# A change to a kernel

A Trainium2 kernel in Tile for eight cores. Each change is traced through the code before it is run; then its result is given, and at the end why.

## The inputs

From the reference program:

~~~python
D_MODEL = 1024
BATCH = 1
SEQ = 256
DEPTH = 1
HEAD_DIM = 64
N_DIFF_HEADS = D_MODEL // HEAD_DIM // 2
DIFF_QK_DIM = HEAD_DIM // 2
N_DIL_HEADS = D_MODEL // HEAD_DIM // 2
N_HEADS_TOTAL = N_DIFF_HEADS + N_DIL_HEADS
MIX_WIDTH = N_HEADS_TOTAL * HEAD_DIM
DIL_PATTERNS = ((128, 1), (512, 4), (2048, 16))
Q_BLOCK = 128
N_EXPERTS = 32
TOP_K = 4
D_FF = D_MODEL
SWIGLU_LIMIT = 7.0
SWIGLU_ALPHA = 1.702
MOE_BLOCK = 256
NORM_EPS = 1e-5
DIFF_Q_COLS = N_DIFF_HEADS * 2 * DIFF_QK_DIM
DIFF_K_COLS = N_DIFF_HEADS * 2 * DIFF_QK_DIM
DIFF_V_COLS = N_DIFF_HEADS * HEAD_DIM
DIL_Q_COLS = N_DIL_HEADS * HEAD_DIM
DIL_K_COLS = N_DIL_HEADS * HEAD_DIM
DIL_V_COLS = N_DIL_HEADS * HEAD_DIM
IN_COLS = DIFF_Q_COLS + DIFF_K_COLS + DIFF_V_COLS + DIL_Q_COLS + DIL_K_COLS + DIL_V_COLS
kernel_name = "hybrid_diffattn_dilated_moe_block"
_drawn_inputs = setup_float32
def setup_float32(seed: int = 0) -> dict:
    key = jax.random.key(0)
    ks = jax.random.split(key, 18)
    f32 = jnp.float32
    nrm = lambda k, shape, scale: jax.random.normal(k, shape, f32) * scale
    return {
        "x": nrm(ks[0], (BATCH, SEQ, D_MODEL), 1.0),
        "attn_norm_w": 1.0 + nrm(ks[1], (DEPTH, D_MODEL), 0.02),
        "w_in": nrm(ks[2], (DEPTH, D_MODEL, IN_COLS), D_MODEL ** -0.5),
        "diff_lambda_q1": nrm(ks[3], (DEPTH, DIFF_QK_DIM), 0.1),
        "diff_lambda_k1": nrm(ks[4], (DEPTH, DIFF_QK_DIM), 0.1),
        "diff_lambda_q2": nrm(ks[5], (DEPTH, DIFF_QK_DIM), 0.1),
        "diff_lambda_k2": nrm(ks[6], (DEPTH, DIFF_QK_DIM), 0.1),
        "diff_subln_w": 1.0 + nrm(ks[7], (DEPTH, HEAD_DIM), 0.02),
        "w_out": nrm(ks[8], (DEPTH, MIX_WIDTH, D_MODEL), MIX_WIDTH ** -0.5),
        "ffn_norm_w": 1.0 + nrm(ks[9], (DEPTH, D_MODEL), 0.02),
        "router_w": nrm(ks[10], (DEPTH, D_MODEL, N_EXPERTS), D_MODEL ** -0.5),
        "router_b": nrm(ks[11], (DEPTH, N_EXPERTS), 0.01),
        "w_gate_up": nrm(ks[12], (DEPTH, N_EXPERTS, D_MODEL, 2 * D_FF), D_MODEL ** -0.5),
        "b_gate_up": nrm(ks[13], (DEPTH, N_EXPERTS, 2 * D_FF), 0.01),
        "w_down": nrm(ks[14], (DEPTH, N_EXPERTS, D_FF, D_MODEL), D_FF ** -0.5),
        "b_down": nrm(ks[15], (DEPTH, N_EXPERTS, D_MODEL), 0.01),
        "final_norm_w": 1.0 + nrm(ks[16], (D_MODEL,), 0.02),
    }
def setup_float32(seed=0):
    import zlib
    import numpy as np
    out = dict(_drawn_inputs(seed))
    spreads = {}
    factors = {'b_gate_up': 8.0, 'b_down': 8.0, 'final_norm_w': 2.858}
    for name, (base, spread) in spreads.items():
        noise = np.random.default_rng([zlib.crc32(name.encode()), seed]).standard_normal(out[name].shape)
        drawn = base * np.exp(spread * noise) if base else spread * noise
        out[name] = __import__('jax').numpy.asarray(drawn.astype(out[name].dtype))
    for name, factor in factors.items():
        out[name] = (out[name] * factor).astype(out[name].dtype)
    return out
def setup_inputs():
    return {k: jnp.asarray(v).astype(jnp.bfloat16) for k, v in setup_float32(0).items()}
~~~

## The kernel

This version passes the check below. Lines that stand in the diff are not repeated here, as marked.

~~~python
import math
import ml_dtypes
import numpy as np
import concourse.bass as bass
import concourse.tile as tile
# ... lines 6 to 11 stand in the diff
SYNC_DEP = mybir.DependencyInfo(mybir.DependencyClass.Sync, mybir.DependencyReason.DATA)
CORES = ("core_a", "core_b", "hbm")
D = 1024
# ... lines 15 to 20 stand in the diff
NEG = -1e30
LAM_INIT = 0.8 - 0.6 * math.exp(0.0)
def input_shard_spec():
    return {
        "w_out": (None, None, CORES),
        "router_w": (None, CORES, None),
        "w_gate_up": (None, CORES, None, None),
        "b_gate_up": (None, CORES, None),
        "w_down": (None, CORES, None, None),
        "b_down": (None, CORES, None),
# ... lines 31 to 255 stand in the diff
            po = PA.tile([128, 256], F32, name="po", tag="ps")
# ... lines 257 to 265 stand in the diff
            nc.vector.tensor_scalar(rwf[:], rw[:], vecT[:, 17:18], None, ALU.mult)
            for i in range(2):
# ... lines 268 to 284 stand in the diff
        lg = M.tile([128, 66], F32, name="lg")
# ... lines 286 to 294 stand in the diff
        ex = M.tile([128, 2, 32], F32, name="ex")
        ge = M.tile([128, 2, 32], F32, name="ge")
        gs = M.tile([128, 2], F32, name="gs")
        rgs = M.tile([128, 2], F32, name="rgs")
        for i in range(2):
            nc.vector.scalar_tensor_tensor(logit[:, i, :], lg3[:, i, 0:32], r2[:, i:i + 1], rb[:], ALU.mult, ALU.add)
            nc.vector.max(out=m8[:, i, :], in_=logit[:, i, :])
        nc.vector.tensor_scalar(negm[:], m8[:, :, 0], -1.0, None, ALU.mult)
        for i in range(2):
            nc.scalar.activation(ex[:, i, :], logit[:, i, :], ACT.Exp, bias=negm[:, i:i + 1])
        for i in range(2):
            nc.vector.scalar_tensor_tensor(ge[:, i, :], logit[:, i, :], m8[:, i, 3:4], ex[:, i, :], ALU.is_ge, ALU.mult, accum_out=gs[:, i:i + 1])
# ... lines 307 to 317 stand in the diff
        sel = M.tile([128, 8, SLOTS], BF16, name="sel")
        selr = M.tile([128, 2, 4 * SLOTS], BF16, name="selr")
        nc.vector.tensor_tensor(sel[:], iota.unsqueeze(1).to_broadcast([128, 8, SLOTS]),
                                posm[:].rearrange("p i j -> p (i j)").unsqueeze(2).to_broadcast([128, 8, SLOTS]), ALU.is_equal)
        for i in range(2):
            nc.vector.tensor_scalar(selr[:, i, :], sel[:, 4 * i:4 * i + 4, :].rearrange("p j s -> p (j s)"), r2[:, i:i + 1], None, ALU.mult)
        xg = M.tile([128, 8, 4 * SLOTS], BF16, name="xg")
        for k in range(8):
            pg = PM.tile([128, 4 * SLOTS], F32, name=f"pg{k}", tag="ps")
            for i in range(2):
                nc.tensor.matmul(pg[:], lhsT=x2all[:, k, i, :], rhs=selr[:, i, :], start=(i == 0), stop=(i == 1))
            if k % 2 == 0:
                nc.vector.tensor_scalar(xg[:, k, :], pg[:], vecT[:, 8 + k:9 + k], None, ALU.mult)
            else:
                nc.scalar.activation(xg[:, k, :], pg[:], ACT.Copy, scale=vecT[:, 8 + k:9 + k])
        gg = M.tile([128, 2, 4], F32, name="gg")
        nc.vector.tensor_mul(gg[:], gl[:], rgs[:].unsqueeze(2).to_broadcast([128, 2, 4]))
        selg = M.tile([128, 8, SLOTS], BF16, name="selg")
        nc.vector.tensor_mul(selg[:], sel[:], gg[:].rearrange("p i j -> p (i j)").unsqueeze(2).to_broadcast([128, 8, SLOTS]))
# ... lines 337 to 359 stand in the diff
            act = M.tile([128, 8, SLOTS], BF16, name=f"act{j}", tag="act")
            fl = lambda t: t[:].rearrange("p f s -> p (f s)")
            nc.vector.tensor_scalar(g[:], fl(pgu[0]), LIMIT, None, ALU.min)
            nc.scalar.activation(sg[:], g[:], ACT.Sigmoid, scale=ALPHA)
            nc.vector.tensor_scalar(u[:], fl(pgu[1]), LIMIT, -LIMIT, ALU.min, ALU.max)
            nc.vector.scalar_tensor_tensor(u[:], u[:], 1.0, g[:], ALU.add, ALU.mult)
# ... lines 366 to 409 stand in the diff
~~~

## The check

Each version is built for the chip and then run in the instruction-level simulator with its race detector on. The run must end, and the outputs must be finite and agree with the reference within bounds. A version can fail by a data race, a semaphore race, a deadlock, NaN or inf, wrong values, a read of memory that it has not written, or a refusal by the build. The simulator fills memory that was never written with NaN and refuses most reads of bytes that still belong to an earlier tile. Tile gives a tile its slot at its first write; tiles of one tag take their slots in the order in which the code first writes them, while other ready work may be reordered; a deadlock over slots is found when the kernel is built.

## Change 1, to the kernel above

~~~diff
--- before.py
+++ after.py
@@ -6,6 +6,7 @@
 from concourse import mybir
 F32 = mybir.dt.float32
 BF16 = mybir.dt.bfloat16
+F16 = mybir.dt.float16
 ACT = mybir.ActivationFunctionType
 ALU = mybir.AluOpType
 AX = mybir.AxisListType
@@ -15,6 +16,7 @@
 T = 256
 NE_LOC = 4
 SLOTS = 64
+NBUF = 15
 EPS = 1e-5
 LIMIT = 7.0
 ALPHA = 1.702
@@ -31,225 +33,207 @@
     }
 def _tables():
     q = np.arange(128)[:, None]
-    dist, causal, lnm = [], [], []
+    slopes = 2.0 ** (-8.0 * np.arange(1, 17) / 16)
+    bias = np.zeros((8, 128, 768 + SLOTS), np.float32)
     for i in range(2):
-        k = np.arange(128 * (i + 1))[None, :]
-        d = (q + 128 * i) - k
+        n, o = 128 * (i + 1), 128 * i
+        d = (q + 128 * i) - np.arange(n)[None, :]
         ok = d >= 0
         m = (ok & (d <= 128)).astype(np.float64) + (ok & (d % 4 == 0)) + (ok & (d % 16 == 0))
-        dist.append(-d)
-        causal.append(np.where(ok, 0.0, NEG))
-        lnm.append(np.where(m > 0, np.log(np.maximum(m, 1)), NEG))
-    bf = ml_dtypes.bfloat16
-    cat = lambda xs: np.concatenate(xs, axis=1)
+        lnm = np.where(m > 0, np.log(np.maximum(m, 1)), 0.0)
+        for c in range(8):
+            bias[c, :, o:o + n] = np.where(ok, -slopes[2 * c] * d, NEG)
+            bias[c, :, 384 + o:384 + o + n] = np.where(m > 0, -slopes[2 * c + 1] * d + lnm, NEG)
+    bias[:, :, 768:] = np.arange(SLOTS, dtype=np.float32) - 512.0
     tri = (np.arange(128)[:, None] < np.arange(128)[None, :]).astype(np.float32)
-    blk = (np.arange(128)[:, None] % 32 == np.arange(128)[None, :] % 32).astype(np.float32)
-    iota = np.broadcast_to(np.arange(SLOTS, dtype=np.float32) - 512.0, (128, SLOTS))
-    cb = np.concatenate([cat(dist), cat(causal), tri, np.ones((128, 128))], axis=1).astype(bf)
-    cf = np.concatenate([cat(lnm), blk, iota], axis=1).astype(np.float32)
-    slopes = 2.0 ** (-8.0 * np.arange(1, 17) / 16)
-    sl = np.stack([slopes[0::2], slopes[1::2]], axis=1).astype(np.float32)
-    own = np.zeros((8, 128, 2, 32), np.float32)
-    for c in range(8):
-        for t in range(32):
-            own[c, (32 * c + t) % 128, (32 * c + t) // 128, t] = 1.0
-    return cb, cf, sl, own.reshape(8, 128, 64).astype(bf)
+    cb = np.concatenate([np.eye(128), tri], axis=1).astype(ml_dtypes.bfloat16)
+    return cb, bias
 def kernel(tc, ins, outs):
     nc = tc.nc
     out = outs[0]
-    cb_np, cf_np, sl_np, own_np = _tables()
-    ident_d = nc.inline_tensor(np.eye(128).astype(ml_dtypes.bfloat16), name="c_ident")
+    cb_np, bias_np = _tables()
     cb_d = nc.inline_tensor(cb_np, name="c_bf")
-    cf_d = nc.inline_tensor(cf_np, name="c_f32")
-    sl_d = nc.inline_tensor(sl_np, name="c_slope")
-    own_d = nc.inline_tensor(own_np, name="c_own")
+    bias_d = nc.inline_tensor(bias_np, name="c_bias")
     pid_sp = nc.sync.partition_id()
     pid_pool = nc.gpsimd.partition_id()
     pid_dve = nc.vector.partition_id()
     from contextlib import ExitStack
     with ExitStack() as st:
         P = st.enter_context(tc.sbuf_pool(name="persist", bufs=1))
-        W = st.enter_context(tc.sbuf_pool(name="weights", bufs=14))
-        mixall = P.tile([128, 8, 256], BF16, name="mixall")
+        W = st.enter_context(tc.sbuf_pool(name="weights", bufs=NBUF))
+        mixall = P.tile([128, 8, 256], F16, name="mixall")
         lgall = P.tile([128, 8, 66], F32, name="lgall")
         x2all = P.tile([128, 8, 2, 128], BF16, name="x2all")
         recv = P.tile([128, 8, 256], BF16, name="recv")
-        every = P.tile([128, 8, 256], BF16, name="every")
+        every = P.tile([128, 8, 260], BF16, name="every")
         cc = st.enter_context(tc.collective(
             replica_groups=[list(range(8))],
             shared_outs=[mixall[:], lgall[:], x2all[:], recv[:], every[:]],
             sems=5,
         ))
-        ident = P.tile([128, 128], BF16, name="ident")
-        cb = P.tile([128, 1024], BF16, name="cb")
-        cf = P.tile([128, 576], F32, name="cf")
-        sl = P.tile([128, 2], F32, name="sl")
-        own = P.tile([128, 2, 32], BF16, name="own")
+        cb = P.tile([128, 256], BF16, name="cb")
+        ones = P.tile([128, 128], BF16, name="ones")
+        half = P.tile([128, 2], F32, name="half")
         vec = P.tile([32, 128], BF16, name="vec")
         vecT = P.tile([128, 32], F32, name="vecT")
-        lamv = P.tile([128, 4, 32], BF16, name="lamv")
-        wo = P.tile([128, 8, 128], BF16, name="wo")
-        xs = P.tile([128, 2, 128], BF16, name="xs")
+        bias = P.tile([128, 768 + SLOTS], F32, name="bias")
         rw = P.tile([128, 32], BF16, name="rw")
         rb = P.tile([128, 32], BF16, name="rb")
-        fnw = P.tile([128, 256], BF16, name="fnw")
+        fnw = P.tile([128, 128], BF16, name="fnw")
         bgu = P.tile([128, 2048], BF16, name="bgu")
         bd = P.tile([128, 1024], BF16, name="bd")
-        rx = P.tile([128, 2], F32, name="rx")
-        dist = cb[:, 0:384]
-        causal = cb[:, 384:768]
-        tri = cb[:, 768:896]
-        ones = cb[:, 896:1024]
-        lnm = cf[:, 0:384]
-        blk = cf[:, 384:512]
-        iota = cf[:, 512:576]
+        x2res = P.tile([128, 2, 128], F32, name="x2res")
+        ident = cb[:, 0:128]
+        tri = cb[:, 128:256]
+        iota = bias[:, 768:768 + SLOTS]
+        def rsqrt_mean(dst, tmp, ssum, n):
+            nc.vector.tensor_scalar(tmp, ssum, 1.0 / n, EPS, ALU.mult, ALU.add)
+            nc.gpsimd.tensor_tensor(dst, tmp, half[:, 0:dst.shape[1]], ALU.pow)
         with tc.sbuf_pool(name="phase_a", bufs=1) as A, tc.psum_pool(name="psum_a", bufs=8) as PA:
             x = [A.tile([128, D], BF16, name=f"x{i}") for i in range(2)]
             wi = A.tile([128, 8, 6, 64], BF16, name="wi")
+            wo = A.tile([128, 8, 128], BF16, name="wo")
             xsrc = ins["x"][0].rearrange("(i p) d -> i p d", p=128)
             nc.sync.dma_start(out=x[0][:], in_=xsrc[0])
-            nc.scalar.dma_start(out=ident[:], in_=ident_d[:, :])
             nc.scalar.dma_start(out=x[1][:], in_=xsrc[1])
+            nc.scalar.dma_start(out=cb[:], in_=cb_d[:, :])
             wsrc = ins["w_in"][0].rearrange("(k p) (s e) -> p k s e", p=128, s=6)
-            for n, s in enumerate((0, 3, 1, 4, 2, 5)):
-                nc.sync.dma_start(out=wi[:, :, n, :], in_=wsrc[:, :, s, bass.ds(pid_sp * 64, 64)])
+            wdma = []
+            for n, s in ((2, 1), (3, 4), (0, 0), (1, 3), (4, 2), (5, 5)):
+                wdma.append(nc.sync.dma_start(out=wi[:, :, n, :], in_=wsrc[:, :, s, bass.ds(pid_sp * 64, 64)]))
             nc.gpsimd.memset(vec[:], 1.0)
+            nc.gpsimd.dma_start(out=bias[:], in_=bias_d[bass.ds(pid_pool, 1), :, :].rearrange("o p f -> p (o f)"))
             nc.gpsimd.dma_start(out=vec[0:8, :], in_=ins["attn_norm_w"][0].rearrange("(k p) -> k p", p=128))
             nc.gpsimd.dma_start(out=vec[8:16, :], in_=ins["ffn_norm_w"][0].rearrange("(k p) -> k p", p=128))
             nc.gpsimd.dma_start(out=vec[16:17, 0:64], in_=ins["diff_subln_w"][:, :])
             nc.gpsimd.dma_start(out=vec[17:18, :], in_=ins["ffn_norm_w"][:, bass.ds(pid_pool * 128, 128)])
-            nc.gpsimd.dma_start(out=cb[:], in_=cb_d[:, :])
-            nc.gpsimd.dma_start(out=cf[:], in_=cf_d[:, :])
-            nc.gpsimd.dma_start(out=sl[:], in_=sl_d[bass.ds(pid_pool, 1), :].partition_broadcast(128))
             for n, nm in enumerate(("q1", "k1", "q2", "k2")):
-                nc.gpsimd.dma_start(out=lamv[:, n, :], in_=ins[f"diff_lambda_{nm}"][0].partition_broadcast(128))
+                nc.gpsimd.dma_start(out=vec[18 + n:19 + n, 0:32], in_=ins[f"diff_lambda_{nm}"][:, :])
             nc.gpsimd.dma_start(out=wo[0:64, :, :], in_=ins["w_out"][0, 0:512, :].rearrange("(h r) n -> r h n", h=8))
             nc.gpsimd.dma_start(out=wo[64:128, :, :], in_=ins["w_out"][0, 512:1024, :].rearrange("(h r) n -> r h n", h=8))
-            nc.gpsimd.dma_start(out=xs[:], in_=ins["x"][0].rearrange("(i p) d -> p i d", p=128)[:, :, bass.ds(pid_pool * 128, 128)])
             nc.gpsimd.dma_start(out=rw[:], in_=ins["router_w"][0])
             nc.gpsimd.dma_start(out=rb[:], in_=ins["router_b"][0].partition_broadcast(128))
-            nc.gpsimd.dma_start(out=own[:], in_=own_d[bass.ds(pid_pool, 1), :, :].rearrange("o p f -> p (o f)"))
-            for q in range(4):
-                nc.gpsimd.dma_start(out=fnw[32 * q:32 * q + 32, :], in_=ins["final_norm_w"][256 * q:256 * q + 256].partition_broadcast(32))
-            for j in range(NE_LOC):
-                nc.gpsimd.dma_start(out=bgu[32 * j:32 * j + 1, :], in_=ins["b_gate_up"][0, j:j + 1, :])
-                nc.gpsimd.dma_start(out=bd[32 * j:32 * j + 1, :], in_=ins["b_down"][0, j:j + 1, :])
-            chunks = []
-            dmas = []
-            def load_chunk(src, shape, nm):
-                t = W.tile(shape, BF16, name=nm, tag="w")
-                d = nc.sync.dma_start(out=t[:], in_=src)
-                if len(dmas) >= 2:
-                    tc.add_manual_dep(d.ins, dmas[-2].ins.name, SYNC_DEP, reason="stream pacing")
+            dmas = [wdma[1], wdma[3]]
+            def load_chunk(src, shape, nm, tile_=None):
+                t = tile_ if tile_ is not None else W.tile([128, 4096], BF16, name=nm, tag="w")
+                v = t[:].rearrange("p (k n) -> p k n", k=shape[1])
+                d = nc.sync.dma_start(out=v, in_=src)
+                tc.add_manual_dep(d.ins, dmas[-2].ins.name, SYNC_DEP, reason="stream pacing")
                 dmas.append(d)
-                return t
+                return v
             wg, wd = [], []
             for j in range(NE_LOC):
                 gsrc = ins["w_gate_up"][0, j].rearrange("(c k p) n -> c p k n", p=128, k=2)
                 wg.append([load_chunk(gsrc[c], [128, 2, 2048], f"wg{j}_{c}") for c in range(4)])
-                dsrc = ins["w_down"][0, j].rearrange("(c k p) n -> c p k n", p=128, k=4)
-                wd.append([load_chunk(dsrc[c], [128, 4, 1024], f"wd{j}_{c}") for c in range(2)])
+                dsrc = ins["w_down"][0, j].rearrange("(k p) (h n) -> h p k n", p=128, h=2)
+                wd.append([load_chunk(dsrc[h], [128, 8, 512], f"wd{j}_{h}") for h in range(2)])
+            onesf = A.tile([32, 128], F32, name="onesf")
+            identh = A.tile([128, 128], F16, name="identh")
+            nc.vector.memset(onesf[:], 1.0)
+            nc.vector.memset(ones[:], 1.0)
+            nc.vector.memset(half[:], -0.5)
+            ssq = A.tile([128, 2], F32, name="ssq")
+            mx = A.tile([128, 2], F32, name="mx")
+            rx = A.tile([128, 2], F32, name="rx")
+            sqs = [A.tile([128, D], BF16, name=f"sqs{i}") for i in range(2)]
+            nc.vector.scalar_tensor_tensor(sqs[0][:], x[0][:], 1.0, x[0][:], ALU.mult, ALU.mult, accum_out=ssq[:, 0:1])
+            nc.scalar.activation(sqs[1][:], x[1][:], ACT.Square, accum_out=ssq[:, 1:2])
+            nc.vector.tensor_copy(identh[:], ident)
+            rsqrt_mean(rx[:], mx[:], ssq[:], D)
+            xs = A.tile([128, 2, 128], BF16, name="xs")
+            xn = [A.tile([128, D], F16, name=f"xn{i}") for i in range(2)]
+            xT = A.tile([128, 8, 256], F16, name="xT")
+            for i in range(2):
+                nc.vector.tensor_scalar(xn[i][:], x[i][:], rx[:, i:i + 1], None, ALU.mult)
+                nc.gpsimd.tensor_copy(xs[:, i, :], x[i][:, bass.ds(pid_pool * 128, 128)])
             pv = PA.tile([128, 32], BF16, name="pv", tag="ps")
             nc.tensor.transpose(pv[:], vec[:], ident[0:32, 0:32])
             nc.vector.tensor_copy(vecT[:], pv[:])
-            anw = lambda k: vecT[:, k:k + 1]
-            lam = A.tile([128, 4], F32, name="lam")
-            lscr = A.tile([128, 2, 32], F32, name="lscr")
-            nc.vector.tensor_mul(lscr[:], lamv[:].rearrange("p (a b) f -> p a b f", b=2)[:, :, 0, :], lamv[:].rearrange("p (a b) f -> p a b f", b=2)[:, :, 1, :])
-            nc.vector.tensor_reduce(out=lam[:, 0:2], in_=lscr[:], op=ALU.add, axis=AX.X)
-            nc.scalar.activation(lam[:, 2:4], lam[:, 0:2], ACT.Exp)
+            for i in range(2):
+                px = PA.tile([128, 8, 128], F16, name=f"px{i}", tag="ps")
+                for k in range(8):
+                    nc.tensor.transpose(px[:, k, :], xn[i][:, 128 * k:128 * k + 128], identh[:])
+                nc.vector.tensor_mul(xT[:, 0:5, 128 * i:128 * i + 128], px[:, 0:5, :], vecT[:, 0:5].unsqueeze(2).to_broadcast([128, 5, 128]))
+                for k in range(5, 8):
+                    nc.scalar.activation(xT[:, k, 128 * i:128 * i + 128], px[:, k, :], ACT.Copy, scale=vecT[:, k:k + 1])
+            lam = A.tile([128, 2], F32, name="lam")
+            lprod = A.tile([32, 2], F32, name="lprod")
+            lrow = vecT[0:32, 18:22].rearrange("p (a b) -> p a b", b=2)
+            nc.vector.tensor_mul(lprod[:], lrow[:, :, 0], lrow[:, :, 1])
+            plam = PA.tile([128, 2], F32, name="plam", tag="ps")
+            nc.tensor.matmul(plam[:], lhsT=onesf[:], rhs=lprod[:], start=True, stop=True)
+            nc.scalar.activation(lam[:], plam[:], ACT.Exp)
             neglam = A.tile([128, 1], F32, name="neglam")
-            nc.vector.scalar_tensor_tensor(neglam[:], lam[:, 3:4], -LAM_INIT, lam[:, 2:3], ALU.add, ALU.subtract)
-            bdiff = A.tile([128, 384], F32, name="bdiff")
-            bdil = A.tile([128, 384], F32, name="bdil")
-            nc.vector.scalar_tensor_tensor(bdiff[:], dist, sl[:, 0:1], causal, ALU.mult, ALU.add)
-            nc.vector.scalar_tensor_tensor(bdil[:], dist, sl[:, 1:2], lnm, ALU.mult, ALU.add)
+            nc.vector.scalar_tensor_tensor(neglam[:], lam[:, 1:2], -LAM_INIT, lam[:, 0:1], ALU.add, ALU.subtract)
             colscale = A.tile([128, 1], F32, name="colscale")
             nc.vector.memset(colscale[:], 1.0)
             nc.vector.tensor_scalar(colscale[0:64, :], vecT[0:64, 16:17], 1.0 - LAM_INIT, None, ALU.mult)
-            ssq = A.tile([128, 2], F32, name="ssq")
-            sqs = A.tile([128, D], BF16, name="sqs")
-            for i in range(2):
-                nc.scalar.activation(sqs[:], x[i][:], ACT.Square, accum_out=ssq[:, i:i + 1])
-            lnx = A.tile([128, 2], F32, name="lnx")
-            epst = P.tile([128, 1], F32, name="epst")
-            nc.vector.memset(epst[:], EPS)
-            nc.scalar.activation(lnx[:], ssq[:], ACT.Ln, bias=epst[:], scale=1.0 / D)
-            nc.scalar.activation(rx[:], lnx[:], ACT.Exp, scale=-0.5)
-            sc = A.tile([128, 2, 2], F32, name="sc")
-            nc.vector.tensor_scalar(sc[:, :, 0], rx[:], 32 ** -0.5, None, ALU.mult)
-            nc.vector.tensor_scalar(sc[:, :, 1], rx[:], 0.125, None, ALU.mult)
-            xT = A.tile([128, 8, 256], BF16, name="xT")
-            for i in range(2):
-                px = PA.tile([128, 8, 128], BF16, name=f"px{i}", tag="ps")
-                for k in range(8):
-                    nc.tensor.transpose(px[:, k, :], x[i][:, 128 * k:128 * k + 128], ident[:])
-                nc.vector.tensor_mul(xT[:, :, 128 * i:128 * i + 128], px[:], vecT[:, 0:8].unsqueeze(2).to_broadcast([128, 8, 128]))
             pq = PA.tile([128, 256], F32, name="pq", tag="ps")
             pk = PA.tile([128, 256], F32, name="pk", tag="ps")
+            qT = A.tile([128, 256], F16, name="qT")
+            kT = A.tile([128, 256], F16, name="kT")
             for (dst, s) in ((pk, 2), (pq, 0)):
                 for k in range(8):
                     nc.tensor.matmul(dst[:], lhsT=wi[:, k, s:s + 2, :].rearrange("p a b -> p (a b)"), rhs=xT[:, k, :], start=(k == 0), stop=(k == 7))
-            diag = A.tile([128, 2, 128], F32, name="diag")
-            onesf = A.tile([128, 128], F32, name="onesf")
-            nc.vector.memset(onesf[:], 1.0)
-            pr = PA.tile([128, 256], F32, name="pr", tag="ps")
-            for i in range(2):
-                nc.vector.tensor_scalar(diag[:, i, :], ident[:], rx[:, i:i + 1], None, ALU.mult)
-            nc.tensor.matmul(pr[:], lhsT=onesf[:], rhs=diag[:].rearrange("p i k -> p (i k)"), start=True, stop=True)
-            R = A.tile([128, 256], F32, name="R")
-            nc.scalar.copy(R[:], pr[:])
-            qT = A.tile([128, 256], BF16, name="qT")
-            kT = A.tile([128, 256], BF16, name="kT")
-            nc.vector.tensor_mul(kT[:], pk[:], R[:])
+            nc.vector.tensor_copy(kT[:], pk[:])
             nc.scalar.copy(qT[:], pq[:])
-            V = A.tile([128, 2, 128], BF16, name="V")
+            V = A.tile([128, 2, 128], F16, name="V")
             for i in range(2):
                 pvv = PA.tile([128, 128], F32, name=f"pvv{i}", tag="ps")
                 for k in range(8):
                     nc.tensor.matmul(pvv[:], lhsT=xT[:, k, 128 * i:128 * i + 128], rhs=wi[:, k, 4:6, :].rearrange("p a b -> p (a b)"), start=(k == 0), stop=(k == 7))
-                nc.vector.tensor_scalar(V[:, i, :], pvv[:], rx[:, i:i + 1], None, ALU.mult)
-            mixT_ps = PA.tile([128, 256], BF16, name="mixT_ps", tag="ps")
-            rows = ((0, 32), (32, 64), (64, 128))
+                nc.scalar.copy(V[:, i, :], pvv[:])
+            mixT = A.tile([128, 256], F16, name="mixT")
+            mixT_ps = PA.tile([128, 256], F16, name="mixT_ps", tag="ps")
+            tt, ee, ss, pds, pTs, mixs = [], [], [], [], [], []
             for i in range(2):
                 nk = 128 * (i + 1)
-                off = 128 * i
-                t = A.tile([128, 3, nk], F32, name=f"t{i}")
-                e = A.tile([128, 3, nk], BF16, name=f"e{i}")
-                stat = A.tile([128, 16], F32, name=f"stat{i}")
-                for m, (a, b) in enumerate(rows):
-                    ps = PA.tile([128, nk], F32, name=f"s{i}{m}", tag="ps")
-                    nc.tensor.matmul(ps[:], lhsT=qT[a:b, 128 * i:128 * i + 128], rhs=kT[a:b, 0:nk], start=True, stop=True)
-                    bias = (bdil if m == 2 else bdiff)[:, off:off + nk]
-                    nc.vector.scalar_tensor_tensor(t[:, m, :], ps[:], sc[:, i, (1 if m == 2 else 0):(2 if m == 2 else 1)], bias, ALU.mult, ALU.add)
-                nc.vector.tensor_reduce(out=stat[:, 0:3], in_=t[:], op=ALU.max, axis=AX.X, negate=True)
+                tt.append(A.tile([128, 3, nk], F32, name=f"t{i}"))
+                ee.append(A.tile([128, 3, nk], F16, name=f"e{i}"))
+                ss.append(A.tile([128, 16], F32, name=f"stat{i}"))
+                pds.append(A.tile([128, nk], F16, name=f"pd{i}"))
+                pTs.append(A.tile([128, 2, nk], F16, name=f"pT{i}"))
+                mixs.append(A.tile([128, 2, 64], F16, name=f"mix{i}"))
+            for i in (1, 0):
+                nk, off = 128 * (i + 1), 128 * i
+                t = tt[i]
+                psd = [PA.tile([128, nk], F32, name=f"sd{i}{m}", tag="ps") for m in range(2)]
+                psl = PA.tile([128, nk], F32, name=f"sl{i}", tag="ps")
+                for m in range(2):
+                    nc.tensor.matmul(psd[m][:], lhsT=qT[32 * m:32 * m + 32, 128 * i:128 * i + 128], rhs=kT[32 * m:32 * m + 32, 0:nk], start=True, stop=True)
+                nc.tensor.matmul(psl[:], lhsT=qT[64:128, 128 * i:128 * i + 128], rhs=kT[64:128, 0:nk], start=True, stop=True)
+                for m in range(2):
+                    nc.vector.scalar_tensor_tensor(t[:, m, :], psd[m][:], 32 ** -0.5, bias[:, off:off + nk], ALU.mult, ALU.add)
+                nc.vector.scalar_tensor_tensor(t[:, 2, :], psl[:], 0.125, bias[:, 384 + off:384 + off + nk], ALU.mult, ALU.add)
+                nc.vector.tensor_reduce(out=ss[i][:, 0:3], in_=t[:], op=ALU.max, axis=AX.X, negate=True)
+            for i in (1, 0):
+                t, e, stat = tt[i], ee[i], ss[i]
                 for m in range(3):
                     nc.scalar.activation(e[:, m, :], t[:, m, :], ACT.Exp, bias=stat[:, m:m + 1], accum_out=stat[:, 3 + m:4 + m])
                 nc.vector.reciprocal(stat[:, 6:8], stat[:, 4:6])
                 nc.vector.tensor_scalar(stat[:, 8:9], stat[:, 6:7], stat[:, 3:4], neglam[:], ALU.mult, ALU.mult)
-                pd = A.tile([128, nk], BF16, name=f"pd{i}")
-                nc.vector.scalar_tensor_tensor(pd[:], e[:, 1, :], stat[:, 8:9], e[:, 0, :], ALU.mult, ALU.add)
+                nc.vector.scalar_tensor_tensor(pds[i][:], e[:, 1, :], stat[:, 8:9], e[:, 0, :], ALU.mult, ALU.add)
                 nc.vector.tensor_scalar(stat[:, 9:10], stat[:, 3:4], stat[:, 3:4], EPS, ALU.mult, ALU.mult)
-                pp = PA.tile([128, 2, nk], BF16, name=f"pp{i}", tag="ps")
-                for b in range(i + 1):
-                    nc.tensor.transpose(pp[:, 1, 128 * b:128 * b + 128], e[:, 2, 128 * b:128 * b + 128], ident[:])
-                for b in range(i + 1):
-                    nc.tensor.transpose(pp[:, 0, 128 * b:128 * b + 128], pd[:, 128 * b:128 * b + 128], ident[:])
-                pT = A.tile([128, 2, nk], BF16, name=f"pT{i}")
+            for i in (1, 0):
+                nk = 128 * (i + 1)
+                e, stat, pd, pT, mix = ee[i], ss[i], pds[i], pTs[i], mixs[i]
+                pp = PA.tile([128, 2, nk], F16, name=f"pp{i}", tag="ps")
+                for g, s in ((1, e[:, 2, :]), (0, pd[:])):
+                    for b in range(i + 1):
+                        nc.tensor.transpose(pp[:, g, 128 * b:128 * b + 128], s[:, 128 * b:128 * b + 128], identh[:])
                 nc.vector.tensor_copy(pT[:], pp[:])
                 U = PA.tile([128, 2, 64], F32, name=f"U{i}", tag="ps")
-                for g in range(2):
+                for g in (0, 1):
                     for b in range(i + 1):
                         nc.tensor.matmul(U[:, g, :], lhsT=pT[:, g, 128 * b:128 * b + 128], rhs=V[:, b, 64 * g:64 * g + 64], start=(b == 0), stop=(b == i))
-                scr = A.tile([128, 64], BF16, name=f"scr{i}")
+                scr = A.tile([128, 64], F32, name=f"scr{i}")
                 nc.scalar.activation(scr[:], U[:, 0, :], ACT.Square, accum_out=stat[:, 10:11])
-                nc.scalar.activation(stat[:, 11:12], stat[:, 10:11], ACT.Ln, bias=stat[:, 9:10], scale=1.0 / 64)
-                nc.scalar.activation(stat[:, 12:13], stat[:, 11:12], ACT.Exp, scale=-0.5)
-                mix = A.tile([128, 2, 64], BF16, name=f"mix{i}")
+                nc.vector.scalar_tensor_tensor(stat[:, 11:12], stat[:, 10:11], 1.0 / 64, stat[:, 9:10], ALU.mult, ALU.add)
+                nc.gpsimd.tensor_tensor(stat[:, 12:13], stat[:, 11:12], half[:, 0:1], ALU.pow)
                 nc.vector.tensor_scalar(mix[:, 1, :], U[:, 1, :], stat[:, 7:8], None, ALU.mult)
                 nc.vector.tensor_scalar(mix[:, 0, :], U[:, 0, :], stat[:, 12:13], None, ALU.mult)
-                nc.tensor.transpose(mixT_ps[:, 128 * i:128 * i + 128], mix[:].rearrange("p g d -> p (g d)"), ident[:])
-            mixT = A.tile([128, 256], BF16, name="mixT")
+            for i in (1, 0):
+                nc.tensor.transpose(mixT_ps[:, 128 * i:128 * i + 128], mixs[i][:].rearrange("p g d -> p (g d)"), identh[:])
             nc.vector.tensor_scalar(mixT[:], mixT_ps[:], colscale[:], None, ALU.mult)
             inc = cc.remote_dma_broadcast_einops(mixall[:], mixT[:], remote_sem=cc.sems[0], repeat="R p f -> S p R f")
             cc.wait_inc(cc.sems[0], inc, acquire=[mixall[:]])
@@ -257,9 +241,9 @@
             for k in range(8):
                 nc.tensor.matmul(po[:], lhsT=wo[:, k, :], rhs=mixall[:, k, :], start=(k == 0), stop=False)
             for i in range(2):
-                nc.tensor.matmul(po[:, 128 * i:128 * i + 128], lhsT=xs[:, i, :], rhs=ident[:], start=False, stop=(i == 1))
+                nc.tensor.matmul(po[:, 128 * i:128 * i + 128], lhsT=xs[:, i, :], rhs=ident, start=False, stop=(i == 1))
             x2T = A.tile([128, 256], F32, name="x2T")
-            nc.scalar.copy(x2T[:], po[:])
+            nc.vector.tensor_copy(x2T[:], po[:])
             x2b = A.tile([128, 2, 128], BF16, name="x2b")
             lgp = A.tile([128, 2, 33], F32, name="lgp")
             rwf = A.tile([128, 32], F32, name="rwf")
@@ -268,17 +252,21 @@
                 pt = PA.tile([128, 128], F32, name=f"pt{i}", tag="ps")
                 for k in range(8):
                     nc.tensor.matmul(pt[:], lhsT=mixall[:, k, 128 * i:128 * i + 128], rhs=wo[:, k, :], start=(k == 0), stop=False)
-                nc.tensor.matmul(pt[:], lhsT=ident[:], rhs=xs[:, i, :], start=False, stop=True)
+                nc.tensor.matmul(pt[:], lhsT=ident, rhs=xs[:, i, :], start=False, stop=True)
                 scr2 = A.tile([128, 128], BF16, name=f"scr2{i}")
                 nc.scalar.activation(scr2[:], pt[:], ACT.Square, accum_out=lgp[:, i, 32:33])
-                nc.vector.tensor_copy(x2b[:, i, :], pt[:])
                 pl = PA.tile([128, 32], F32, name=f"pl{i}", tag="ps")
                 nc.tensor.matmul(pl[:], lhsT=x2T[:, 128 * i:128 * i + 128], rhs=rwf[:], start=True, stop=True)
                 nc.vector.tensor_copy(lgp[:, i, 0:32], pl[:])
+                nc.scalar.copy(x2res[:, i, :], pt[:])
+                nc.vector.tensor_copy(x2b[:, i, :], pt[:])
             inc = cc.remote_dma_broadcast_einops(lgall[:], lgp[:].rearrange("p i n -> p (i n)"), remote_sem=cc.sems[1], repeat="R p f -> S p R f")
             inc2 = cc.remote_dma_broadcast_einops(x2all[:].rearrange("p r i d -> p r (i d)"), x2b[:].rearrange("p i d -> p (i d)"), remote_sem=cc.sems[2], repeat="R p f -> S p R f")
             cc.wait_inc(cc.sems[1], inc, acquire=[lgall[:]])
             cc.wait_inc(cc.sems[2], inc2, acquire=[x2all[:]])
+            nc.gpsimd.dma_start(out=bgu[0:128:32, :], in_=ins["b_gate_up"][0])
+            nc.gpsimd.dma_start(out=bd[0:128:32, :], in_=ins["b_down"][0])
+            nc.gpsimd.dma_start(out=fnw[:], in_=ins["final_norm_w"][bass.ds(pid_pool * 128, 128)].partition_broadcast(128))
         M = st.enter_context(tc.sbuf_pool(name="moe", bufs=1))
         PY = st.enter_context(tc.psum_pool(name="psum_y", bufs=1))
         PM = st.enter_context(tc.psum_pool(name="psum_m", bufs=4))
@@ -286,9 +274,8 @@
         nc.vector.tensor_reduce(out=lg[:], in_=lgall[:].rearrange("p r f -> p f r"), op=ALU.add, axis=AX.X)
         lg3 = lg[:].rearrange("p (i n) -> p i n", i=2)
         r2 = M.tile([128, 2], F32, name="r2")
-        lnr = M.tile([128, 2], F32, name="lnr")
-        nc.scalar.activation(lnr[:], lg3[:, :, 32], ACT.Ln, bias=epst[:], scale=1.0 / D)
-        nc.scalar.activation(r2[:], lnr[:], ACT.Exp, scale=-0.5)
+        mr = M.tile([128, 2], F32, name="mr")
+        rsqrt_mean(r2[:], mr[:], lg3[:, :, 32], D)
         logit = M.tile([128, 2, 32], F32, name="logit")
         m8 = M.tile([128, 2, 8], F32, name="m8")
         negm = M.tile([128, 2], F32, name="negm")
@@ -307,11 +294,13 @@
         nc.vector.reciprocal(rgs[:], gs[:])
         gl = M.tile([128, 2, 4], F32, name="gl")
         ml = M.tile([128, 2, 4], BF16, name="ml")
+        lo = M.tile([128, 2, 4], F32, name="lo")
+        nc.vector.tensor_copy(lo[:], logit[:, :, bass.ds(pid_dve * 4, 4)])
+        nc.vector.tensor_tensor(ml[:], lo[:], m8[:, :, 3:4].to_broadcast([128, 2, 4]), ALU.is_ge)
         nc.vector.tensor_copy(gl[:], ge[:, :, bass.ds(pid_dve * 4, 4)])
-        nc.vector.tensor_scalar(ml[:], gl[:], 0.0, None, ALU.is_gt)
         pp = PM.tile([128, 2, 4], F32, name="ppos", tag="ps")
         nc.tensor.matmul(pp[:, 0, :], lhsT=tri, rhs=ml[:, 0, :], start=True, stop=True)
-        nc.tensor.matmul(pp[:, 1, :], lhsT=ones, rhs=ml[:, 0, :], start=True, stop=False)
+        nc.tensor.matmul(pp[:, 1, :], lhsT=ones[:], rhs=ml[:, 0, :], start=True, stop=False)
         nc.tensor.matmul(pp[:, 1, :], lhsT=tri, rhs=ml[:, 1, :], start=False, stop=True)
         posm = M.tile([128, 2, 4], F32, name="posm")
         nc.vector.scalar_tensor_tensor(posm[:], ml[:], -512.0, pp[:], ALU.mult, ALU.add)
@@ -337,23 +326,24 @@
         ppt = PM.tile([SLOTS, 4, 256], BF16, name="ppt", tag="ps")
         for j in range(4):
             for i in range(2):
-                nc.tensor.transpose(ppt[:, j, 128 * i:128 * i + 128], selg[:, 4 * i + j, :], ident[:])
+                nc.tensor.transpose(ppt[:, j, 128 * i:128 * i + 128], selg[:, 4 * i + j, :], ident)
         PT = M.tile([SLOTS, 4, 256], BF16, name="PT")
         nc.scalar.copy(PT[:], ppt[:])
-        y = PY.tile([128, 8, 256], F32, name="y")
+        y = PY.tile([128, 2, 1024], F32, name="y")
+        yb = M.tile([128, 8, 2, 128], BF16, name="yb")
         for j in range(NE_LOC):
             b0 = 32 * j
-            pgu = []
+            pgu = [PM.tile([128, 8, SLOTS], F32, name=f"pgu{j}{h}", tag="ps") for h in range(2)]
             for h in range(2):
-                pz = PM.tile([128, 8, SLOTS], F32, name=f"pgu{j}{h}", tag="ps")
                 for f in range(8):
                     col = 1024 * h + 128 * f
-                    nc.tensor.matmul(pz[:, f, :], lhsT=bgu[b0:b0 + 1, col:col + 128], rhs=ones[b0:b0 + 1, 0:SLOTS], start=(f == 0), stop=False, skip_group_check=True)
-                for f in range(8):
-                    col = 1024 * h + 128 * f
-                    for k in range(8):
-                        nc.tensor.matmul(pz[:, f, :], lhsT=wg[j][k // 2][:, k % 2, col:col + 128], rhs=xg[:, k, SLOTS * j:SLOTS * j + SLOTS], start=False, stop=(k == 7), skip_group_check=True)
-                pgu.append(pz)
+                    nc.tensor.matmul(pgu[h][:, f, :], lhsT=bgu[b0:b0 + 1, col:col + 128], rhs=ones[b0:b0 + 1, 0:SLOTS], start=(f == 0), stop=False, skip_group_check=True)
+            for c in range(4):
+                for h in range(2):
+                    for f in range(8):
+                        col = 1024 * h + 128 * f
+                        for k in (2 * c, 2 * c + 1):
+                            nc.tensor.matmul(pgu[h][:, f, :], lhsT=wg[j][c][:, k % 2, col:col + 128], rhs=xg[:, k, SLOTS * j:SLOTS * j + SLOTS], start=False, stop=(k == 7), skip_group_check=True)
             g = M.tile([128, 8 * SLOTS], F32, name=f"g{j}", tag="g")
             u = M.tile([128, 8 * SLOTS], F32, name=f"u{j}", tag="u")
             sg = M.tile([128, 8 * SLOTS], F32, name=f"sg{j}", tag="sg")
@@ -366,44 +356,42 @@
             nc.vector.tensor_mul(fl(act), u[:], sg[:])
             dn = M.tile([SLOTS, D], BF16, name=f"dn{j}", tag="dn")
             for h in range(2):
+                cols = slice(512 * h, 512 * h + 512)
                 pdn = PM.tile([SLOTS, 512], F32, name=f"pdn{j}{h}", tag="ps")
-                nc.tensor.matmul(pdn[:], lhsT=ones[b0:b0 + 1, 0:SLOTS], rhs=bd[b0:b0 + 1, 512 * h:512 * h + 512], start=True, stop=False)
+                nc.tensor.matmul(pdn[:], lhsT=ones[b0:b0 + 1, 0:SLOTS], rhs=bd[b0:b0 + 1, cols], start=True, stop=False)
                 for f in range(8):
-                    nc.tensor.matmul(pdn[:], lhsT=act[:, f, :], rhs=wd[j][f // 4][:, f % 4, 512 * h:512 * h + 512], start=False, stop=(f == 7))
-                if h == 0:
-                    nc.vector.tensor_copy(dn[:, 0:512], pdn[:])
-                else:
-                    nc.scalar.copy(dn[:, 512:1024], pdn[:])
-            for r in range(8):
-                for q in range(4):
-                    nc.tensor.matmul(y[32 * q:32 * q + 32, r, :], lhsT=PT[:, j, 32 * r:32 * r + 32], rhs=dn[:, 256 * q:256 * q + 256],
-                                     start=(j == 0 and r % 2 == 0), stop=(j == 3), skip_group_check=True)
-        yb = M.tile([128, 8, 256], BF16, name="yb")
-        for b in range(4):
-            dst, src = yb[:, 2 * b:2 * b + 2, :], y[:, 2 * b:2 * b + 2, :]
-            if b % 2 == 0:
-                nc.vector.tensor_copy(dst, src)
-            else:
-                nc.scalar.copy(dst, src)
-        inc = cc.remote_dma_broadcast_einops(recv[:], yb[:], remote_sem=cc.sems[3], rearrange="R p S f -> S p R f")
+                    nc.tensor.matmul(pdn[:], lhsT=act[:, f, :], rhs=wd[j][h][:, f, :], start=False, stop=(f == 7))
+                nc.vector.tensor_copy(dn[:, 512 * h:512 * h + 256], pdn[:, 0:256])
+                nc.scalar.copy(dn[:, 512 * h + 256:512 * h + 512], pdn[:, 256:512])
+                for i in range(2):
+                    nc.tensor.matmul(y[:, i, cols], lhsT=PT[:, j, 128 * i:128 * i + 128], rhs=dn[:, cols],
+                                     start=(j == 0), stop=(j == NE_LOC - 1), skip_group_check=True)
+                if j == NE_LOC - 1:
+                    ysl = lambda i: (yb[:, 4 * h:4 * h + 4, i, :], y[:, i, cols].rearrange("p (s d) -> p s d", d=128))
+                    nc.vector.tensor_copy(*ysl(0))
+                    nc.scalar.copy(*ysl(1))
+        inc = cc.remote_dma_broadcast_einops(recv[:], yb[:].rearrange("p s i d -> p s (i d)"), remote_sem=cc.sems[3], rearrange="R p S f -> S p R f")
         cc.wait_inc(cc.sems[3], inc, acquire=[recv[:]])
         pf = PM.tile([128, 256], F32, name="pf", tag="ps")
-        for q in range(4):
-            for i in range(2):
-                nc.tensor.matmul(pf[32 * q:32 * q + 32, :], lhsT=own[:, i, :], rhs=x2all[:, 2 * q:2 * q + 2, i, :], start=(i == 0), stop=False, skip_group_check=True)
         for r in range(8):
-            nc.tensor.matmul(pf[:], lhsT=ident[:], rhs=recv[:, r, :], start=False, stop=(r == 7), skip_group_check=True)
-        fs = M.tile([128, 4], F32, name="fs")
+            nc.tensor.matmul(pf[:], lhsT=ident, rhs=recv[:, r, :], start=(r == 0), stop=(r == 7))
+        x3 = M.tile([128, 256], F32, name="x3")
+        msg = M.tile([128, 260], BF16, name="msg")
+        msgf = msg[:, 256:260].bitcast(F32)
         scr3 = M.tile([128, 256], BF16, name="scr3")
-        nc.scalar.activation(scr3[:], pf[:], ACT.Square, accum_out=fs[:, 0:1])
-        pb = PM.tile([128, 1], F32, name="pb", tag="ps")
-        nc.tensor.matmul(pb[:], lhsT=blk, rhs=fs[:, 0:1], start=True, stop=True)
-        nc.scalar.activation(fs[:, 1:2], pb[:], ACT.Ln, bias=epst[:], scale=1.0 / D)
-        nc.scalar.activation(fs[:, 2:3], fs[:, 1:2], ACT.Exp, scale=-0.5)
-        fin = M.tile([128, 256], BF16, name="fin")
-        nc.vector.scalar_tensor_tensor(fin[:], pf[:], fs[:, 2:3], fnw[:], ALU.mult, ALU.mult)
-        inc = cc.remote_dma_broadcast_einops(every[:], fin[:], remote_sem=cc.sems[4], repeat="R p f -> S p R f")
+        nc.vector.tensor_add(x3[:], pf[:], x2res[:].rearrange("p i d -> p (i d)"))
+        for i in range(2):
+            nc.scalar.activation(scr3[:, 128 * i:128 * i + 128], x3[:, 128 * i:128 * i + 128], ACT.Square, accum_out=msgf[:, i:i + 1])
+        nc.vector.tensor_mul(msg[:, 0:256].rearrange("p (i d) -> p i d", i=2), x3[:].rearrange("p (i d) -> p i d", i=2), fnw[:].unsqueeze(1).to_broadcast([128, 2, 128]))
+        inc = cc.remote_dma_broadcast_einops(every[:], msg[:], remote_sem=cc.sems[4], repeat="R p f -> S p R f")
         cc.wait_inc(cc.sems[4], inc, acquire=[every[:]])
-        odst = out[0].rearrange("(r t) (q f) -> q t r f", t=32, q=4)
-        for q in range(4):
-            (nc.sync if q % 2 == 0 else nc.scalar).dma_start(out=odst[q], in_=every[32 * q:32 * q + 32, :, :])
+        tot = M.tile([128, 2], F32, name="tot")
+        mt = M.tile([128, 2], F32, name="mt")
+        rt = M.tile([128, 2], F32, name="rt")
+        nc.vector.tensor_reduce(out=tot[:], in_=every[:, :, 256:260].bitcast(F32).rearrange("p r i -> p i r"), op=ALU.add, axis=AX.X)
+        rsqrt_mean(rt[:], mt[:], tot[:], D)
+        osb = [M.tile([128, 8, 128], BF16, name=f"osb{i}") for i in range(2)]
+        odst = out[0].rearrange("(i p) d -> i p d", p=128)
+        for i in range(2):
+            nc.vector.tensor_scalar(osb[i][:], every[:, :, 128 * i:128 * i + 128], rt[:, i:i + 1], None, ALU.mult)
+            (nc.sync if i == 0 else nc.scalar).dma_start(out=odst[i], in_=osb[i][:].rearrange("p r d -> p (r d)"))
~~~

### Trace

1. Hunks in order.
- `F16`, and `NBUF = 15` (was 14) for tag `w`.
- `_tables`: per-core `bias` [8,128,832], `cb` [128,256].
- Persist pool: `mixall` F16, `every` [128,8,260], new `ones`, `half`, `bias`, `x2res`; `wo`, `xs`, `rx` move to phase A; `own`, `lamv`, `epst` go.
- Loads: new `wi` order, lambdas into `vec` rows 18 to 21, chunk tiles [128,4096], `w_down` cut by columns.
- Attention: x normalised first, F16 chain, row tiles in order (1, 0), `pow` on GpSimd.
- After w_out: `x2res` saved; `bgu`, `bd`, `fnw` loaded late.
- MoE: `lo`/`ml` comparison, c-outer gate matmuls, `y` [128,2,1024], `yb` [128,8,2,128].
- Tail: `pf`, `x3`, `msg` with two bitcast F32 words, `every`, `osb`.

2. Tables. For i=0, n=128 and o=0; for i=1, n=256 and o=128. The readers take `bias[:, off:off + nk]` and `bias[:, 384 + off:384 + off + nk]` with off 0 and 128: columns 0..127, 128..383, 384..511, 512..767. These match the writers. Iota sits at 768..831, all 64 columns filled. `-slopes[2*c]*d` and the log multiplicity equal the old products. Core selection is `bass.ds(pid_pool, 1)` on the Pool queue with Pool's id. Contents agree.

3. Is any removed name still read? `ident` is now an access pattern on `cb`, and each former `ident[:]` in the diff became `ident`; `pv` uses `ident[0:32, 0:32]`. `ones` is a tile written by memset. `epst`, `lnm`, `blk`, `own`, `sc` have no reader left. The unchanged printed lines use `vecT`, `rb`, `iota`, `r2` and `rgs`, all defined.

4. Space. W is 15 × 8192 = 122880 bytes. Persist: 18560 for the five shared tiles, about 12064 for the rest. Phase A adds about 40960 (x 4096, wi 6144, wo 2048, sqs 4096, xn 4096, xT 4096, and the rest). The total is about 194500 of roughly 212900 usable. The MoE pool comes after phase A and is smaller. It fits with about 18 KB spare.

5. Weight ring: can it hang? There are 4 × (4+2) = 24 chunks on the sync queue; chunks 0 to 14 take fresh slots, and chunk 15 needs `wg0_0` released. Expert 0 reads wg0_0..3, wd0_0, wd0_1 in load order and none needs a chunk beyond 5. Chunk 23 needs the ninth release, inside expert 1, whose chunks 6 to 11 are resident. The final sync store follows all chunks. Pacing starts with `dmas[-2]` = `wdma[1]`, then `wdma[3]`, then chunk 0: always an earlier DMA. No cycle appears.

6. Chunk views. `wg` view is [128,2,2048], indexed `k % 2` for k in (2c, 2c+1): c=0 gives 0,1; c=3 gives k=6,7. `wd` source `(k p) (h n)` gives row k·128+p, column h·512+n, read as `wd[j][h][:, f, :]` against `act[:, f, :]`. Contraction indices line up.

7. `wi`: slot pairs (2,1),(3,4),(0,0),(1,3),(4,2),(5,5) place diff q, dil q, diff k, dil k, diff v, dil v in slots 0 to 5. Readers use 2:4 for k, 0:2 for q, 4:6 for v. Only the loading order differs.

8. Lambda. Rows 18 to 21, columns 0..31, become vecT columns 18..21 on partitions 0..31. `lrow` pairs (q1,k1),(q2,k2); the K=32 ones matmul sums them onto 128 partitions. `neglam` = lam2 − 0.2 − lam1, the required sign. The memset of all of `vec` precedes the row DMAs, with Tile ordering the overlap.

9. PSUM phase A, tag `ps`, 8 slots. First-write order: pv, px0, px1, plam, pk, pq, pvv0, pvv1, sd10, sd11, sl1, sd00, sd01, sl0, pp1, U1, pp0, U0, mixT_ps, po, pt0, pl0, pt1, pl1. Each is drained by a reader needing no later `ps` tile: sd10 to `t`, pp1 to `pT`, U1 to `scr` and `mix`. `mixT_ps` is first written after both `mix` tiles and drained by `mixT`. No hold-and-wait.

10. Could VectorE and ScalarE collide in one bank? `px[:, 0:5, :]` goes to VectorE and `px[:, 5:8, :]` to ScalarE, both in one 2 KiB bank; `pdn` is split likewise. The Trainium skill's PSUM page says such same-bank reads collide and need ordering by bank and quadrant. These are accesses to one Tile tensor, and Tile serialises same-bank pairs of two engines within a tensor. Closed by that tracking, not by the disjoint columns.

11. `y`: 8 KiB, 4 banks, with 4 from PM making 8. Bank = 2i+h. `start=(j == 0)` opens each bank once, and each matmul covers all 512 columns and 128 partitions, so no bit clearing hits another group. For j=3, `ysl` reads bank h (VectorE) and 2+h (ScalarE), after their last matmul. `pgu`: the f=0 bias matmul clears the bank's bits, the other f overwrite, then k=0..7 add for each f. Accumulation survives the c-outer order, since no later `start` touches the bank.

12. Numerics of normalised x. `xn` carries rx, so R and the per-row factors go; the scales 32^-0.5 and 0.125 stay. F16 ranges: e at most 1, the differential half of mix at unit RMS and its dilated half an average of V, q and k of a few units. No overflow. `rsqrt_mean` gives (mean+EPS)^-0.5, a positive base. All `pow` operands are in SBUF; the U square goes through `stat`, so GpSimd never touches PSUM.

13. Mixed dtypes: `wo` and `wi` BF16 against F16 moving data. The Trainium skill does not say that the two 16-bit operands must share a dtype. Transposes write F16 PSUM from F16 input with `identh`, copied from `ident` first.

14. Routing: `lo` copies the same F32 logits that fed `m8`, so `is_ge` marks the same top four; `ml` is 0/1. `pp` uses tri, then ones and tri, as needed for the running count.

15. Late loads: `bgu[0:128:32, :]` steps partitions in dim 0 only, landing rows at 0,32,64,96, exactly the `b0` rows read. `fnw` is this core's 128 columns, matching `x2res`.

16. Tail. `yb` slice s=4h+k holds columns 128s..128s+127 for both token halves; it goes to core s. `pf` sums eight contributions, token rows by (i, d), and `x2res` has the same layout. `msg` columns 0..255 are written by the product, 256..259 by two F32 accumulators at byte 512, 4-aligned. Rows of `every` step 520 bytes, so the F32 view is aligned; `tot` sums the eight cores. `osb[i]` orders (r d), matching model columns. All 260 columns are written before sending.

17. Nothing followed led to a failure. Riskiest access: the bitcast F32 sums inside the BF16 `msg`/`every`, closed by `accum_out=msgf[:, i:i + 1]` before the broadcast and by the `cc.sems[4]` wait. Remaining doubt is builder acceptance of `pow` on GpSimd and of BF16-by-F16 matmuls. The forecast is a pass.

Verdict before the run: it passes the check (chance of passing: 79 in 100).

### Result

The version produced NaN or inf.

~~~text
concourse.bass_interp.WorkerFailure: Worker process crashed during simulation: 1 (exit code 1), 2 (exit code 1), 3 (exit code 1), 6 (exit code 1), 7 (exit code 1), 8 (exit code 1)
Worker 1 raised bass_rust.NonfiniteError: msg_1307 has 1 nan elements, 0.0030048076923076925%
(The other workers' errors are in this exception's `raised`, and on stderr.)
~~~

## Trying a fix

The message, from worker 1, counts one NaN in msg: 0.0030048% is 1 / 33280, and 33280 = 128 * 260, so elements were counted as BF16. The change lays two F32 sums per row into columns 256..259 through `msgf`, but `remote_dma_broadcast_einops(every[:], msg[:], ...)` reads them as BF16. Each sum's low half is then arbitrary mantissa bits; 1 pattern in 256 has an all-ones exponent. With 256 sums per core, about one NaN or infinity per core is expected, and six workers failed. No sum need be non-finite. The message must carry genuine BF16 values. Rounding each sum to a BF16 high part plus its BF16 remainder keeps 260 columns; an all-F32 message would double `every`. The receiver's bitcast has the same slip. `lgp` and `x2b` are sent in their own dtypes.

~~~diff
--- before.py
+++ after.py
@@ -378,9 +378,11 @@
         x3 = M.tile([128, 256], F32, name="x3")
         msg = M.tile([128, 260], BF16, name="msg")
-        msgf = msg[:, 256:260].bitcast(F32)
+        ssx = M.tile([128, 2], F32, name="ssx")
         scr3 = M.tile([128, 256], BF16, name="scr3")
         nc.vector.tensor_add(x3[:], pf[:], x2res[:].rearrange("p i d -> p (i d)"))
         for i in range(2):
-            nc.scalar.activation(scr3[:, 128 * i:128 * i + 128], x3[:, 128 * i:128 * i + 128], ACT.Square, accum_out=msgf[:, i:i + 1])
+            nc.scalar.activation(scr3[:, 128 * i:128 * i + 128], x3[:, 128 * i:128 * i + 128], ACT.Square, accum_out=ssx[:, i:i + 1])
+        nc.vector.tensor_copy(msg[:, 256:258], ssx[:])
+        nc.vector.tensor_tensor(msg[:, 258:260], ssx[:], msg[:, 256:258], ALU.subtract)
         nc.vector.tensor_mul(msg[:, 0:256].rearrange("p (i d) -> p i d", i=2), x3[:].rearrange("p (i d) -> p i d", i=2), fnw[:].unsqueeze(1).to_broadcast([128, 2, 128]))
         inc = cc.remote_dma_broadcast_einops(every[:], msg[:], remote_sem=cc.sems[4], repeat="R p f -> S p R f")
@@ -389,5 +391,7 @@
         mt = M.tile([128, 2], F32, name="mt")
         rt = M.tile([128, 2], F32, name="rt")
-        nc.vector.tensor_reduce(out=tot[:], in_=every[:, :, 256:260].bitcast(F32).rearrange("p r i -> p i r"), op=ALU.add, axis=AX.X)
+        tot4 = M.tile([128, 4], F32, name="tot4")
+        nc.vector.tensor_reduce(out=tot4[:], in_=every[:, :, 256:260].rearrange("p r c -> p c r"), op=ALU.add, axis=AX.X)
+        nc.vector.tensor_add(tot[:], tot4[:, 0:2], tot4[:, 2:4])
         rsqrt_mean(rt[:], mt[:], tot[:], D)
         osb = [M.tile([128, 8, 128], BF16, name=f"osb{i}") for i in range(2)]
~~~

All 260 columns now hold numeric BF16 values, finite whenever the sums are. High part plus remainder keeps about 16 significant bits, ample under `rsqrt_mean`. Columns 256, 257 are the high parts and 258, 259 the remainders of the two halves, so adding `tot4[:, 0:2]` and `tot4[:, 2:4]` matches them. Two tiny M tiles are added; the message shape is unchanged. The remaining risk is a race or an accuracy fault that the early stop hid. Chance of passing: 88 in 100.

The patched version passed the check.

The run confirms that BF16 parts pass the check, accuracy and races included; no chip ran the patched version. The patch only quiets the check: it encodes the sums anew, gives up their exact F32 transfer, and removes no fault that a chip would have met. "The message must carry genuine BF16 values" is too strong: a pair of finite BF16 values also forms a finite F32 word, so the same bytes judged through an F32 view would be finite if the sums and products are. "The receiver's bitcast has the same slip" is false: it was the right inverse and only had to follow the new encoding.

## Why change 1 failed

The message names `msg`, and its percentage fits one NaN among the 33280 BF16 elements of the tile. So `msg` was judged for finiteness as BF16, the dtype of both the tile and the access `msg[:]`, although bits within it were F32. The message does not name the instruction; that it was the transfer that reads all of `msg` is inferred. NaN alone takes 254 of 65536 patterns, about 1 in 258.

In the earlier kernel `fs` was a separate F32 tile, and `every` carried only BF16 results.

On a chip the bytes would be moved unchanged and read back through `.bitcast(F32)`; only the checker objects.

The trace in hindsight. Step 16 went wrong. It reached the place, "256..259 by two F32 accumulators at byte 512, 4-aligned", and tested alignment, layout and that every column is written. It did not ask what those bytes mean as BF16. Step 17 then named this the riskiest access and closed it with the write before the broadcast and the `cc.sems[4]` wait, which settle order and not value.

The printed lines allowed that question, though only the message shows that an intermediate tile is judged as well: `msg` is declared BF16, `every[:], msg[:]` passes the whole tile undivided, and the check lists "NaN or inf" among the failures. At the rate above, at least one of eight cores was almost certain to show a NaN.

The space total, the slot counts and the bank walk recount correctly. Step 3 is wrong in one harmless point: not each former `ident[:]` became `ident`, since the `px`, `pp` and `mixT_ps` transposes now take `identh[:]`. Step 13 calls the F16 side the moving data, but in the `pvv` and `pt` matmuls the F16 operand is the stationary `lhsT`; this is harmless too. The doubts about `pow` and mixed 16-bit operands are settled for the build and the simulator: the patched version keeps both and passed.

To carry over. When F32 values are packed by bitcast into a BF16 tile, decode their low halves as BF16 and ask whether the simulator's finiteness check will see them; sending each value as a BF16 high part and a BF16 remainder avoids this, at the cost of exact F32.
